# A change to a kernel

A Trainium2 kernel in raw Bass. Each change is traced through the code before it is run; then its result is given, and at the end why.

## The inputs

From the reference program:

~~~python
D_MODEL = 2048
BATCH = 1
SEQ = 512
DEPTH = 1
HEAD_DIM = 128
HEADS_PER_GROUP = 4
DILATED_GROUPS = ((128, 1), (512, 4), (2048, 16))
N_ATTN_HEADS = HEADS_PER_GROUP * len(DILATED_GROUPS)
ATTN_WIDTH = N_ATTN_HEADS * HEAD_DIM
ATTN_OUT_WIDTH = HEADS_PER_GROUP * HEAD_DIM
ATTN_BLOCK = 128
ROPE_THETA = 10000.0
CONV_CHANNELS = D_MODEL // 2
CONV_WIDTH = 31
N_BRANCHES = 2
IN_SPLITS = [ATTN_WIDTH, 2 * ATTN_WIDTH, 3 * ATTN_WIDTH, 3 * ATTN_WIDTH + 2 * CONV_CHANNELS]
IN_COLS = 3 * ATTN_WIDTH + 2 * CONV_CHANNELS + N_BRANCHES * D_MODEL
PEER_HEADS = 8
PEER_N_KEYS = 128
PEER_N_EXPERTS = PEER_N_KEYS * PEER_N_KEYS
PEER_QUERY_DIM = 256
PEER_HALF = PEER_QUERY_DIM // 2
PEER_TOPK = 16
PEER_CHUNK = 128
NORM_EPS = 1e-6
MASK_VALUE = -1e30
kernel_name = 'hybrid_dilated_conformer_peer_block'
_drawn_inputs = setup_inputs
def setup_inputs(seed: int = 0) -> dict:
    key = jax.random.key(seed)
    ks = jax.random.split(key, 20)
    f32 = jnp.float32
    D = D_MODEL
    nrm = lambda k, shape, scale: jax.random.normal(k, shape, f32) * scale
    return {
        'x': nrm(ks[0], (BATCH, SEQ, D), 1.0),
        'c': nrm(ks[1], (BATCH, D), 1.0),
        'positions': (jnp.arange(SEQ, dtype=jnp.int32)[None, :]
                      + jax.random.randint(ks[2], (BATCH, 1), 0, 4096, dtype=jnp.int32)),
        'ada_w': nrm(ks[3], (DEPTH, D, 6 * D), 0.5 * D ** -0.5),
        'ada_b': nrm(ks[4], (DEPTH, 6 * D), 0.01),
        'norm_gains': 1.0 + nrm(ks[5], (DEPTH, 4, D), 0.05),
        'w_in': nrm(ks[6], (DEPTH, D, IN_COLS), D ** -0.5),
        'w_attn_o': nrm(ks[7], (DEPTH, ATTN_OUT_WIDTH, D), ATTN_OUT_WIDTH ** -0.5),
        'conv_w': nrm(ks[8], (DEPTH, CONV_WIDTH, 1, CONV_CHANNELS), CONV_WIDTH ** -0.5),
        'conv_b': nrm(ks[9], (DEPTH, CONV_CHANNELS), 0.01),
        'conv_ln_g': 1.0 + nrm(ks[10], (DEPTH, CONV_CHANNELS), 0.05),
        'conv_ln_b': nrm(ks[11], (DEPTH, CONV_CHANNELS), 0.01),
        'w_conv_o': nrm(ks[12], (DEPTH, CONV_CHANNELS, D), CONV_CHANNELS ** -0.5),
        'w_out': nrm(ks[13], (DEPTH, D, D), D ** -0.5),
        'peer_w_q': nrm(ks[14], (DEPTH, D, PEER_HEADS * PEER_QUERY_DIM), D ** -0.5),
        'peer_sub_keys': nrm(ks[15], (DEPTH, PEER_HEADS, 2, PEER_N_KEYS, PEER_HALF), PEER_HALF ** -0.5),
        'peer_down': nrm(ks[16], (DEPTH, PEER_N_EXPERTS, D), D ** -0.5),
        'peer_up': nrm(ks[17], (DEPTH, PEER_N_EXPERTS, D), (PEER_HEADS * PEER_TOPK) ** -0.5),
    }
def setup_inputs(seed=0):
    import zlib
    import numpy as np
    out = dict(_drawn_inputs(seed))
    spreads = {}
    factors = {'conv_ln_b': 3.607}
    for name, (base, spread) in spreads.items():
        noise = np.random.default_rng([zlib.crc32(name.encode()), seed]).standard_normal(out[name].shape)
        drawn = base * np.exp(spread * noise) if base else spread * noise
        out[name] = __import__('jax').numpy.asarray(drawn.astype(out[name].dtype))
    for name, factor in factors.items():
        out[name] = (out[name] * factor).astype(out[name].dtype)
    return out
~~~

## The kernel

This version passes the check below. Parts that the changes do not touch are left out, as marked.

~~~python
import concourse.bass as bass
from concourse import mybir
from contextlib import ExitStack
import itertools
D = 2048
S = 512
P = 128
DH = 128
HG = 4
NG = 3
DILATIONS = (1, 4, 16)
AW = NG * HG * DH
CC = D // 2
CW = 31
CO = CC // P
PH = 8
TK = 16
KT = D // P
TT = S // P
NT = 512
EPS = 1e-6
SCALE = float(DH) ** -0.5
MASK = -1e30
LOWEST = -3.4028235e38
GLU0 = 3 * AW
# ... lines 26 to 32 stand in the diff
UP_LAG = 22
WIDE = 208
END = BLOCKS + 64
C_ID = 0
C_ONE = C_ID + P
C_SEL = C_ONE + P
C_INV = C_SEL + P
C_SGN = C_INV + 1
C_EPS = C_SGN + 1
C_IOTA = C_EPS + 1
C_M0 = C_IOTA + TK
C_M1 = C_M0 + TT * 2 * P
C_M2 = C_M1 + P
C_END = C_M2 + P
S_C = 0
S_ADAB = S_C + KT
S_GAIN = S_ADAB + 6 * KT
S_CB = S_GAIN + 4 * KT
S_LG = S_CB + CO
# ... lines 52 to 76 left out
                v += 4
            else:
                a += 4
    return done, act, dve
DONE, ATOOK, VTOOK = tail_counts()
def chunk_ends():
    out, plain = [], 0
    for c in range(len(STAGES)):
        for kind, i, k in tail_groups(c):
            for _ in range(k - 1):
                plain += 1
                out.append((False, plain))
            if k:
                out.append((True, DONE[c, kind, i] + 4))
    return out
ENDS = chunk_ends()
LAST = len(STAGES) - 1
TAIL_END = DONE[LAST, "sc", 3] + 4
# ... lines 95 to 102 stand in the diff
    assert len(out) == len(ENDS) - ALONE
    return out
def reached(chunks):
    return PACE[chunks - 1 - ALONE] if chunks > ALONE else 0
PACE = block_pace()
def slot_table(count, *spans):
    table, fills, last = [], {}, {}
    for b in range(count):
        at, slots = max(span for span in spans if span[0] <= b)
        s = (b - at) % slots
        table.append((s, fills.get(s, 0), last.get(s)))
        fills[s] = fills.get(s, 0) + 1
        last[s] = b
    return table
# ... lines 117 to 124 stand in the diff
        on_dve |= {(5 + 3 * g, 2), (5 + 3 * g, 3), (6 + 3 * g, 0), (6 + 3 * g, 1), (6 + 3 * g, 2)}
    count, n = {}, [0, 0]
    for chunk in itertools.product(range(13), range(4)):
        n[chunk in on_dve] += 1
        count[chunk] = n[chunk in on_dve]
    return on_dve, count
LOW_ON_DVE, LOW_COUNT = low_counts()
EARLY = (3, 4, 7, 10)
class Steps:
    def __init__(self, eng, sem):
        self.eng, self.sem, self.n = eng, sem, 0
    def did(self, ins):
        ins.then_inc(self.sem, 1)
        self.n += 1
        return self.n
    def seen(self, value):
        self.eng.wait_ge(self.sem, value)
    def link(self, ins):
        self.seen(self.did(ins))
def block_kernel(nc, x, ada_w, w_in, w_attn_o, w_conv_o, w_out, w_q, down, up, keysT, pos, small, const, out):
# ... lines 145 to 152 left out
    with ctx:
        def sem(name):
            return ctx.enter_context(nc.semaphore(name))
        FRONT = 112
        front = ctx.enter_context(nc.sbuf_tensor("front", [P, FRONT * 256], fp32))
# ... lines 158 to 160 left out
        ps = psum[:, :].rearrange("p (b n) -> p b n", b=8)
        KB = 256
        def view(kb, *dims):
            size = 1
            for d in dims:
                size *= d
            where, start = (front, int(kb * KB)) if kb < FRONT else (back, int(kb * KB) - FRONT * KB)
            a = where[:, start:start + size]
            if len(dims) == 2:
                return a.rearrange("p (a b) -> p a b", a=dims[0])
            if len(dims) == 3:
                return a.rearrange("p (a b c) -> p a b c", a=dims[0], b=dims[1])
            return a
# ... lines 174 to 185 left out
        junk0 = view(32, D)
        xt = view(112, TT, D)
# ... lines 188 to 211 left out
        csil = view(201.5, KT)
# ... lines 213 to 219 left out
        conv_sum = [view(203.5 + 2 * b, S) for b in range(2)]
        stats = view(203.5, TT, NG, 2 * HG)
        coef = view(204, TT, NG, HG)
        stat_m = view(204.3, TT, HG)
        stat_d = view(204.5, TT, HG)
        ident = cst[:, C_ID:C_ID + P]
        ones = cst[:, C_ONE:C_ONE + P]
        same = cst[:, C_SEL:C_SEL + P]
        mask0 = cst[:, C_M0:C_M0 + TT * 2 * P].rearrange("p (b k) -> p b k", b=TT)
        mask1 = [None, cst[:, C_M1:C_M1 + P], cst[:, C_M2:C_M2 + P]]
        inv_freq = cst[:, C_INV:C_INV + 1]
        sgn = cst[:, C_SGN:C_SGN + 1]
        eps = cst[:, C_EPS:C_EPS + 1]
        iota = cst[:, C_IOTA:C_IOTA + TK]
        sc_w = sml[:, S_CW:S_CW + CO * CW].rearrange("p (c j) -> p c j", c=CO)
        gain = sml[:, S_GAIN:S_GAIN + 4 * KT].rearrange("p (g k) -> p g k", g=4)
        adab = sml[:, S_ADAB:S_ADAB + 6 * KT].rearrange("p (g k) -> p g k", g=6)
        tring = [view(kb, 4, NT) for kb in T_KB]
# ... lines 238 to 244 stand in the diff
        keys = [view(104, KT, P), view(169, KT, P)]
        sc = [view(kb, KT, P) for kb in (169, 144, 152, 144)]
        row = view(191, S - P)
        h2r = view(177, D)
        diag = view(24, 32, 32)
        g3r = view(28, NT)
        zs = view(30, NT)
        d_row = [view(kb, D) for kb in D_KB]
        u_row = [view(kb, D) for kb in U_KB]
        M = 193 + C_M0 / KB
        hot = view(M, 4 * TK, TK)
        idx4 = view(M + 4, 2, P).bitcast(u32)
        cand = view(202.5, 2, TK * TK)
        gate4 = view(204.5, 2, P)
        gate = view(205.5, PH, TK)
        v12 = view(206, HG, TK)
        i12 = view(206.25, HG, TK).bitcast(u32)
        i12f = view(206.5, HG, TK)
        picked = view(206.75, 2, 2, TK)
        pair = view(207, 2, 2, TK).bitcast(u32)
        pairf = view(207.25, 2 * 2 * TK)
        top = view(207.5, 2, TK)
        topi = view(207.625, 2, TK).bitcast(u32)
        den = view(202.4, 2)
        rden = view(202.42, 2)
        zq = view(202.44, 4)
        pre = view(202.1, 2, TK)
        gel = view(202.225, 2, TK)
        actv = view(201.5, 2, TK)
        scr_o = nc.dram_tensor("attn_parts", [NG, S, OW], fp32, kind="Internal").ap()
        consts_in = sem("consts_in")
        pos_in = sem("pos_in")
        x_in = [sem(f"x_in{t}") for t in range(TT)]
        ada_in = [sem(f"ada_in{s}") for s in range(4)]
# ... lines 279 to 285 stand in the diff
        early_done = sem("early_done")
        early_read = sem("early_read")
        w_in_sem = [sem(f"w_in{s}") for s in range(4)]
        w_used = sem("w_used")
        w_high_done, w_low_done, w_low_dve = sem("w_high_done"), sem("w_low_done"), sem("w_low_dve")
        h_high = sem("h_high")
        csil_ready = sem("csil_ready")
        xn_ready = sem("xn_ready")
        std_ready = sem("std_ready")
        xT_done = sem("xT_done")
        modT_done = sem("modT_done")
        ab_ready = sem("ab_ready")
        hT_ready = sem("hT_ready")
        angle_ready = sem("angle_ready")
        trig_ready = sem("trig_ready")
        proj_done = sem("proj_done")
        sig_ready = sem("sig_ready")
        glu_ready = sem("glu_ready")
        rope_ready = sem("rope_ready")
# ... lines 305 to 331 left out
        h_joined = sem("h_joined")
        t_in = [sem(f"t_in{s}") for s in range(len(T_KB))]
# ... lines 334 to 353 left out
        g3_done = sem("g3_done")
        g3_ready = sem("g3_ready")
# ... lines 356 to 372 left out
        def _(sp):
            def ada_load(q):
                for i in range(4):
                    for j in range(2):
                        n = 8 * q + 2 * i + j
                        if n >= 4:
                            sp.wait_ge((ada_used, ada_summed)[j], n // 2 - 1)
                        c0 = (1 - j) * D + q * NT
                        nc.sync.dma_start(first_ada[n % 4], ada_w[i * NT:(i + 1) * NT, c0:c0 + NT]
# ... lines 382 to 385 left out
            def early_load(G, half):
                phase = EARLY.index(G)
                j, q = phase // 2, 2 * (phase % 2) + half
                for i in range(4):
                    n = 8 * phase + 4 * half + i
                    if n >= 4:
                        sp.wait_ge(early_used, n - 3)
                    nc.sync.dma_start(early_ada[phase][i], ada_w[i * NT:(i + 1) * NT, (2 + j) * D + q * NT:(2 + j) * D + (q + 1) * NT]
                                      .rearrange("(k p) c -> p k c", p=P)).then_inc(early_in[i], 16)
            def w_load(c0, G):
                for s in range(4):
                    if G - 1 in EARLY and s == 0:
                        if G - 1 == EARLY[1]:
                            sp.wait_ge(glu_ready, 8)
                        if G - 1 > EARLY[1]:
                            heads = HG * ((G - 5) // 3)
                            sp.wait_ge(pv_done, heads)
                            sp.wait_ge(z_ready, heads)
                        early_load(G - 1, 0)
                    if s < 3:
                        sp.wait_ge(w_used, 3 * (G - 1) + s + 1)
                    else:
                        sp.wait_ge(proj_done, 4 * G)
                    chunk(s, c0)
                    if G - 1 in EARLY and s == 0:
                        early_load(G - 1, 1)
            for q in range(4):
                ada_load(q)
                chunk(q, GLU0 + CC)
            w_load(GLU0, 1)
            w_load(GLU0 + CC + NT, 2)
            w_load(GLU0 + NT, 3)
            for g in range(NG):
                for part in range(3):
                    w_load(g * NT + part * AW, 4 + 3 * g + part)
            at = 0
# ... lines 422 to 427 stand in the diff
                nc.sync.dma_start(dst[s], src).then_inc(t_in[s], 16)
                at += 1
            def rows(w, r0, n, c0):
                put([r[:, 0:n // P, :] for r in tring], w[r0:r0 + n, c0:c0 + NT].rearrange("(k p) c -> p k c", p=P))
            def stores(J):
                sp.wait_ge(out_ready, J + 1)
                r0 = 32 * J
                for c in range(4):
                    nc.sync.dma_start(out[r0:r0 + 32, c * NT:(c + 1) * NT], zs[32 * c:32 * c + 32, :]).then_inc(out_stored, 16)
            stored = 0
            def behind():
                nonlocal stored
                while 32 * stored + 62 <= reached(at - 7):
                    stores(stored)
                    stored += 1
            sp.wait_ge(proj_done, 52)
            nc.sync.dma_start(keys[0].rearrange("p k c -> p (k c)"), keysT).then_inc(keys_in, 16)
            for c, (kind, t0, n) in enumerate(STAGES):
                if kind == "mix":
                    for cg in range(4):
# ... lines 448 to 450 left out
                        for s in range(4):
                            rows(w_in, s * NT, NT, GATE0 + D + cg * NT)
# ... lines 453 to 459 left out
                else:
                    if NTH[c] == 1:
                        sp.wait_ge(routed, 4)
# ... lines 463 to 473 left out
                            behind()
            for J in range(stored, GROUPS):
                stores(J)
            sp.wait_ge(out_stored, 64 * GROUPS)
        @block.gpsimd
        def _(pool):
            def low(G, s):
                pool.wait_ge(w_high_done, 4 * G + s + 1)
                nc.gpsimd.tensor_tensor(wl[s], ring[s], wh[s % 2].bitcast(fp32), ALU.subtract).then_inc(w_low_done, 1)
            for s in range(4):
                low(0, s)
                for k in range(4 * s, 4 * s + 4):
                    pool.wait_ge(h_high, k + 1)
                    nc.gpsimd.tensor_tensor(x_low[:, k, :], h_tmp[k % 2], x_high[:, k, :].bitcast(fp32),
                                            ALU.subtract).then_inc(hT_ready, 1)
            for G in range(1, 13):
                for s in range(4):
                    if (G, s) not in LOW_ON_DVE:
# ... lines 492 to 501 stand in the diff
                    out=row_, out_offset=None, in_=table[:, :],
                    in_offset=bass.IndirectOffsetOnAxis(ap=idx4[:, t % 2, c:c + 1], axis=0),
                ).then_inc(into, 16)
            pool.wait_ge(ada2_used, 2 * KT)
            for i in range(BLOCKS + UP_LAG):
                if i < BLOCKS:
                    s, _, prev = D_SLOT[i]
                    if i % 128 < 32 and i % 8 == 0:
                        pool.wait_ge(routed, 4 * (i // 128) + i % 128 // 8 + 1)
                    if prev is not None:
                        pool.wait_ge(dots_done, prev + 1)
                    if i == WIDE:
                        pool.wait_ge(g_done, TAIL_END)
                    gather(down, d_row[s], i, d_in[s])
                b = i - UP_LAG
                if b >= 0:
                    s, _, prev = U_SLOT[b]
                    if prev is not None:
# ... lines 520 to 524 left out
        def _(pe):
# ... lines 526 to 534 left out
            def columns(bank, at, sums, count):
                for k in range(count):
                    ins = mm(ps[:, bank, at + k:at + k + 1], sums[:, k * P:(k + 1) * P], ones[:, 0:1], True, True)
# ... lines 538 to 584 left out
            def shift_rows(q, i):
# ... lines 586 to 589 left out
                for kk in range(4):
                    ins = mm(ps[32 * kk:32 * kk + 32, 3, :], csil[:, 4 * i + kk:4 * i + kk + 1].to_broadcast([P, 32]),
# ... lines 592 to 697 left out
            def modulation_columns(j):
# ... lines 699 to 702 left out
                pe.wait_ge(ada2_used, KT * (j - 1))
                columns(7, KT * j, acc[j % 2], KT).then_inc(adaT_done, 1)
            def g3_rows():
                pe.wait_ge(modc_ready, 3)
                for kb in range(4):
                    for c in range(4):
                        ins = mm(ps[32 * c:32 * c + 32, 7, kb * P:(kb + 1) * P],
                                 modc[:, 3, 4 * c + kb:4 * c + kb + 1].to_broadcast([P, 32]), ident, True, True)
                ins.then_inc(g3_done, 1)
            def h2_quarter(J, i):
                if i or J:
                    pe.wait_ge(h2r_ready, 4 * J + i)
                else:
                    pe.wait_ge(g3_ready, 1)
# ... lines 717 to 762 left out
            def chunk_in():
                s, fills, _ = T_SLOT[chunk_at]
# ... lines 765 to 792 left out
            def mix(c):
                _, t0, n = STAGES[c]
                for cg in range(4):
                    if cg:
                        group(4, 4, hT, plain, t0, n, dve_took, VTOOK[c, "co", cg - 1])
                    elif c == 0:
                        pe.wait_ge(h_joined, 1)
                        group(4, 4, hT, plain, t0, n, None, 0)
                        ln_squares()
                    else:
                        pe.wait_ge(h_joined, 4)
# ... lines 804 to 818 left out
            def rest(c):
# ... lines 820 to 833 left out
                    elif i == 0:
                        group(4, 4, mixT, mix_at, t0, n, act_took, ATOOK[c - 1, "sc", 3], before)
                    else:
                        group(4, 4, mixT, mix_at, t0, n, act_took, ATOOK[c, "out", i - 1], before)
                    if r == 0 and i == 0:
                        modulation_columns(3)
                pe.wait_ge(act_took, ATOOK[c, "out", 3] + 4)
                squares(sqt, 4, False, True).then_inc(ss_done, 1)
                for t in range(n // P):
                    x_t = x_row[chunk_in()]
                    for m in range(4):
                        if t:
                            pe.wait_ge(dve_took, VTOOK[c, "x", t - 1] + m + 1)
                        for k in range(4):
                            ins = nc.tensor.transpose(ps[:, m, k * P:(k + 1) * P], x_t[:, (4 * m + k) * P:(4 * m + k + 1) * P], ident)
                        ins.then_inc(g_done, 1)
                    chunk_at += 1
                for kk in range(8):
                    pe.wait_ge(sq2_ready, 8 * r + kk + 1)
# ... lines 853 to 858 stand in the diff
                    def scores():
                        for m in range(4):
                            pe.wait_ge(act_took, ATOOK[c, "q", i] + m + 1)
                            for t in range(n // P):
                                ins = mm(ps[:, m, t * P:(t + 1) * P], sqt[:, m, t * P:(t + 1) * P], keys[min(r, 1)][:, 4 * i + m, :], True, True)
                            ins.then_inc(g_done, 1)
                    if i == 0:
                        group(4, 4, hT, plain, t0, n, dve_took, VTOOK[c, "x", n // P - 1], None, scores)
# ... lines 867 to 874 stand in the diff
                    rest(c)
            retrieve(END)
        @block.scalar
        def _(act):
            st = Steps(act, act_step)
            A = nc.scalar.activation
            nc.scalar.dma_start(sml, small).then_inc(consts_in, 16)
            nc.scalar.dma_start(cst, const).then_inc(consts_in, 16)
            nc.scalar.dma_start(cosT.bitcast(i32), pos[0:1, :].to_broadcast([P, S])).then_inc(pos_in, 16)
            for t in range(TT):
                nc.scalar.dma_start(xt[:, t, :], x[t * P:(t + 1) * P, :]).then_inc(x_in[t], 16)
            act.wait_ge(consts_in, 32)
            A(csil, sml[:, S_C:S_C + KT], ACT.Silu).then_inc(csil_ready, 1)
            for t in range(TT):
                act.wait_ge(x_in[t], 16)
                st.link(A(junk0, xt[:, t, :], ACT.Square, accum_out=ssq[:, t:t + 1]))
            A(std[:, 0:TT], ssq[:, 0:TT], ACT.Sqrt, scale=1.0 / D, bias=eps).then_inc(std_ready, 1)
            act.wait_ge(angle_ready, 1)
            A(sinT, rt1, ACT.Sin).then_inc(trig_ready, 1)
            A(cosT, rt2, ACT.Sin).then_inc(trig_ready, 1)
            def first_high(G, s):
# ... lines 896 to 901 left out
                A(wh[s % 2], ring[s], ACT.Copy).then_inc(w_high_done, 1)
            for q in range(4):
                first_high(0, q)
                act.wait_ge(ab_ready, q + 1)
                for k in range(4 * q, 4 * q + 4):
# ... lines 907 to 909 left out
                    st.link(A(h_tmp[k % 2], ps[:, k % 3, :], ACT.Identity, scale=colA[:, k:k + 1], bias=colB[:, k:k + 1]))
                    A(x_high[:, k, :], h_tmp[k % 2], ACT.Copy).then_inc(h_high, 1)
            for i in range(2):
                first_high(2 * i + 1, 0)
                for m in range(4):
# ... lines 915 to 917 left out
                    A(sig[:, m, :], ps[:, 4 + m, :], ACT.Sigmoid).then_inc(sig_ready, 1)
# ... lines 919 to 926 left out
            for g in range(NG):
# ... lines 928 to 931 left out
                for t in range(TT):
# ... lines 933 to 935 left out
                    A(v_sb[:, t, :], ps[:, 4 + t, :], ACT.Copy).then_inc(v_ready, 1)
                if more:
                    first_high(7 + 3 * g, 1)
                def exps(h):
                    H = HG * g + h
                    act.wait_ge(centred, H + 1)
                    A(sm[h % 2][:, :, W0:], sm[h % 2][:, :, W0:], ACT.Exp).then_inc(p_ready, 1)
                exps(0)
                for h in range(HG):
# ... lines 945 to 949 left out
                    if g == 0:
                        A(probT[h % 2][:, 1:, :], T_[:, 1:, :], ACT.Copy).then_inc(pT_ready, 1)
                    else:
                        odd = T_.rearrange("p (b two) k -> p b two k", two=2)[:, :, 1, :]
                        A(probT[h % 2].rearrange("p (b two) k -> p b two k", two=2)[:, :, 1, :], odd, ACT.Copy).then_inc(pT_ready, 1)
# ... lines 955 to 959 left out
                    A(o_sb[:, :, h * DH:(h + 1) * DH], ps[:, 6 + h % 2, :].rearrange("p (b d) -> p b d", b=TT), ACT.Copy).then_inc(o_ready, 1)
# ... lines 961 to 977 left out
            A(coef, coef, ACT.Exp).then_inc(gexp_ready, 1)
            for c in range(CO):
                act.wait_ge(ln_centred, c + 1)
                A(sq[:, c, :], cv[:, c, :], ACT.Square).then_inc(ln_sq, 1)
            def conv_activation():
                act.wait_ge(ln_var, 1)
                A(ln_std, ln_std, ACT.Sqrt).then_inc(ln_std_ready, 1)
                for c in range(CO):
                    act.wait_ge(ln_norm, c + 1)
                    A(cv[:, c, :], cv[:, c, :], ACT.Silu, scale=sml[:, S_LG + c:S_LG + c + 1],
                      bias=sml[:, S_LB + c:S_LB + c + 1]).then_inc(convT_ready, 1)
            def attention_turned(t):
                act.wait_ge(attnT_done, t + 1)
                A(attnT[:, :, t * P:(t + 1) * P], ps[:, 4 + t % 2, :].rearrange("p (h d) -> p h d", h=HG), ACT.Copy).then_inc(attnT_ready, 1)
            def gate_exp(t, n):
                act.wait_ge(gap2_ready, 4 * t + n + 1)
                g_ = gate[:, 2 * n:2 * n + 2, :]
                A(g_, g_, ACT.Exp).then_inc(exp2_ready, 1)
            def h2_quarters(J):
                for i in range(4):
# ... lines 998 to 1000 left out
                    A(h2r[:, i * NT:(i + 1) * NT], ps[:, 7, :], ACT.Copy).then_inc(h2r_ready, 1)
            def unit_gelu(n):
                act.wait_ge(dots_done, 16 * (n + 1))
                A(gel[:, n % 2, :], pre[:, n % 2, :], ACT.Gelu).then_inc(gelu_ready, 1)
            def block_weights(b):
# ... lines 1006 to 1010 left out
                A(diag[:, b % 32, :], same[:, 0:32], ACT.Copy, scale=actv[:, n % 2, b % 16:b % 16 + 1]).then_inc(diag_ready, 1)
            def z_squares(J):
# ... lines 1013 to 1015 left out
                A(ps[:, 7, :], ps[:, 4 + J % 2, :], ACT.Square, accum_out=zq[:, 0:1]).then_inc(zsq_ready, 1)
            def z_std(J):
                act.wait_ge(zss_done, J + 1)
                A(zq[:, 1:2], ps[:, 7, 0:1], ACT.Sqrt, scale=1.0 / D, bias=eps).then_inc(zstd_ready, 1)
            pos_ = 0
            def retrieve(upto):
                nonlocal pos_
                while pos_ < upto:
# ... lines 1024 to 1039 left out
                    if t == TT - 1 and b % 128 >= 44 and (b % 128 - 44) % 24 == 0 and n < 4:
                        gate_exp(t, n)
# ... lines 1042 to 1047 left out
            def mix(c):
                _, t0, n = STAGES[c]
                tok = slice(t0, t0 + n)
                for cg in range(4):
                    passed(3)
                    for m in range(4):
                        act.wait_ge(g_done, DONE[c, "ga", cg] + m + 1)
                        A(mixT[:, mix_at(4 * cg + m), tok], ps[:, m, 0:n], ACT.Sigmoid).then_inc(act_took, 1)
# ... lines 1056 to 1058 left out
                    for m in range(4):
# ... lines 1060 to 1064 left out
                        A(sgc[:, m, 0:n], ps[:, m, 0:n], ACT.Sigmoid).then_inc(act_took, 1)
# ... lines 1066 to 1069 left out
            def rest(c):
                (_, t0, n), r = STAGES[c], NTH[c]
                tok = slice(t0, t0 + n)
                for i in range(4):
                    passed(3)
                    for m in range(4):
                        act.wait_ge(g_done, DONE[c, "out", i] + m + 1)
                        A(hT[:, 4 * i + m, tok], ps[:, m, 0:n], ACT.Copy)
                        if i == 0 and m == 0 and STAGES[c - 1][0] == "mix":
                            act.wait_ge(mix_ready, 16 * (NTH[c - 1] + 1))
                        if i and m == 0:
                            act.wait_ge(sqs_used, 10 * r + i)
                        A(sqt[:, m, 0:n], ps[:, m, 0:n], ACT.Square).then_inc(act_took, 1)
                    passed(1)
                act.wait_ge(ss_done, 2 * r + 1)
                A(row[:, 0:n], ps[:, 6, 0:n], ACT.Sqrt, scale=1.0 / D, bias=eps).then_inc(std2_ready, 1)
                act.wait_ge(dve_took, VTOOK[c, "x", n // P - 1] + 4)
                for kk in range(8):
                    if kk >= 2:
                        act.wait_ge(sqs_used, 10 * r + 3 + kk - 1)
                    A(sqt[:, 2 * (kk % 2):2 * (kk % 2) + 2, 0:n], mixT[:, 2 * kk:2 * kk + 2, tok], ACT.Square).then_inc(sq2_ready, 1)
                act.wait_ge(ss_done, 2 * r + 2)
                A(row[:, 0:n], ps[:, 6, 0:n], ACT.Sqrt, scale=1.0 / D, bias=eps).then_inc(std2_ready, 1)
                passed(n // P)
# ... lines 1094 to 1099 stand in the diff
                        act.wait_ge(g_done, DONE[c, "q", i] + m + 1)
                        if m == 0 and i:
                            act.wait_ge(g_done, DONE[c, "sc", i - 1] + 4)
                        A(sqt[:, m, 0:n], ps[:, m, 0:n], ACT.Copy).then_inc(act_took, 1)
                    for m in range(4):
                        act.wait_ge(g_done, DONE[c, "sc", i] + m + 1)
                        for t in range(t0 // P, (t0 + n) // P):
# ... lines 1107 to 1119 stand in the diff
                    rest(c)
            retrieve(END)
        @block.vector
        def _(dve):
            st = Steps(dve, dve_step)
            V = nc.vector
            dve.wait_ge(consts_in, 32)
            dve.wait_ge(pos_in, 16)
            st.link(V.tensor_copy(rt1, cosT.bitcast(i32)))
            st.link(V.tensor_scalar(rt1, rt1, inv_freq, None, ALU.mult))
            st.link(V.tensor_scalar(rt2, rt1, 1.0 / TWO_PI, ROUND, ALU.mult, ALU.add))
            st.link(V.tensor_scalar(rt2, rt2, ROUND, None, ALU.subtract))
            for c in (PI_C1, PI_C2, PI_C3):
                st.link(V.scalar_tensor_tensor(rt1, rt2, -c, rt1, ALU.mult, ALU.add))
            st.link(V.tensor_scalar(rt2, rt1, TWO_PI / 4, None, ALU.add))
            st.link(V.tensor_scalar(cosT, rt2, TWO_PI / 2, -TWO_PI, ALU.is_gt, ALU.mult))
            st.link(V.tensor_tensor(rt2, rt2, cosT, ALU.add))
            st.link(V.tensor_scalar(rt1, rt1, PI, -PI, ALU.min, ALU.max))
# ... lines 1138 to 1144 left out
            for q in range(4):
                for i in range(4):
                    n = 8 * q + 2 * i
                    dve.wait_ge(ada_in[n % 4], 16 * (n // 4 + 1))
                    for kk in range(4):
                        total, part = first_sum[0], first_ada[n % 4][:, kk, :]
                        weight = csil[:, 4 * i + kk:4 * i + kk + 1]
                        if i == 0 and kk == 0:
                            ins = V.tensor_scalar(total, part, weight, None, ALU.mult)
                        else:
# ... lines 1155 to 1158 left out
                            ins = V.scalar_tensor_tensor(total, part, weight, total, ALU.mult, ALU.add)
# ... lines 1160 to 1169 left out
                st.link(V.tensor_tensor(colA[:, ks], ps[:, 3, 0:4], adab[:, 1, ks], ALU.add))
                st.link(V.scalar_tensor_tensor(colA[:, ks], colA[:, ks], 1.0, gain[:, 0, ks], ALU.add, ALU.mult))
                V.tensor_tensor(colB[:, ks], ps[:, 3, 4:8], adab[:, 0, ks], ALU.add).then_inc(ab_ready, 1)
# ... lines 1173 to 1178 left out
            def conv_pair(c0, lows, early=None):
# ... lines 1180 to 1182 left out
                for j in range(1, CW):
                    for c in (c0, c0 + 1):
                        total, tap, src = conv_sum[c - c0], sc_w[:, c, j:j + 1], u[:, c, j:j + S]
                        if j == 1:
                            last[c] = st.did(V.tensor_scalar(total, src, tap, sml[:, S_CB + c:S_CB + c + 1], ALU.mult, ALU.add))
                        else:
                            st.seen(last[c])
                            last[c] = st.did(V.scalar_tensor_tensor(total, src, tap, total, ALU.mult, ALU.add))
# ... lines 1191 to 1194 left out
                for c in (c0, c0 + 1):
                    st.seen(last[c])
                    V.scalar_tensor_tensor(cv[:, c, :], cv[:, c, :], sc_w[:, c, 0:1], conv_sum[c - c0],
                                           ALU.mult, ALU.add).then_inc(conv_ready, 1)
            def early_condition(G):
                phase = EARLY.index(G)
                for half in range(2):
# ... lines 1202 to 1205 left out
                    for i in range(4):
                        n = 8 * phase + 4 * half + i
                        dve.wait_ge(early_in[i], 16 * (n // 4 + 1))
                        for k in range(4):
                            part, weight = early_ada[phase][i][:, k, :], csil[:, 4 * i + k:4 * i + k + 1]
# ... lines 1211 to 1213 left out
                            else:
# ... lines 1215 to 1218 left out
                                ins = V.scalar_tensor_tensor(total, part, weight, total, ALU.mult, ALU.add)
# ... lines 1220 to 1223 left out
            def early_modulation(G, bank):
# ... lines 1225 to 1227 left out
                V.tensor_tensor(modc[:, j, ks], ps[:, bank, 0:8], adab[:, 2 + j, ks], ALU.add).then_inc(early_read, 1)
# ... lines 1229 to 1238 left out
            def rope(dst, g, h, bank, n):
# ... lines 1240 to 1246 left out
                if dil == 1:
                    ins = V.tensor_tensor(o, rt1, rt2, ALU.add)
                else:
                    ins = V.tensor_tensor(o.rearrange("p (r l) -> p l r", r=TT), rt1.rearrange("p (l r) -> p l r", r=TT),
                                          rt2.rearrange("p (l r) -> p l r", r=TT), ALU.add)
# ... lines 1252 to 1254 left out
            for g in range(NG):
# ... lines 1256 to 1266 left out
                for h in range(HG):
# ... lines 1268 to 1274 left out
                    V.scalar_tensor_tensor(part, S_[:, :, W0:], SCALE, m_, ALU.mult, ALU.add).then_inc(s_read, 1)
# ... lines 1276 to 1282 left out
                    V.tensor_reduce(o_sb[:, :, HG * DH + HG + h], part, AX, ALU.add).then_inc(z_ready, 1)
            dve.wait_ge(proj_done, 52)
            tokens0 = slice(0, P)
            V.tensor_tensor(hT[:, :, tokens0], x_high[:, :, tokens0].bitcast(fp32), x_low[:, :, tokens0].bitcast(fp32),
                            ALU.add).then_inc(h_joined, 1)
            dve.wait_ge(lnsum_done, 1)
            for c in range(CO):
                V.scalar_tensor_tensor(cv[:, c, :], ps[:, 7, :], -1.0 / CC, cv[:, c, :], ALU.mult, ALU.add).then_inc(ln_centred, 1)
            for t in range(1, TT):
                tokens_t = slice(t * P, (t + 1) * P)
                V.tensor_tensor(hT[:, :, tokens_t], x_high[:, :, tokens_t].bitcast(fp32), x_low[:, :, tokens_t].bitcast(fp32),
                                ALU.add).then_inc(h_joined, 1)
# ... lines 1295 to 1303 left out
            st.link(V.tensor_tensor(stat_d, zz_[:, :, 0, :], zz_[:, :, 1, :], ALU.add))
            st.link(V.tensor_tensor(stat_d, stat_d, zz_[:, :, 2, :], ALU.add))
# ... lines 1306 to 1310 left out
            V.tensor_scalar(ln_std, ps[:, 7, :], 1.0 / CC, EPS, ALU.mult, ALU.add).then_inc(ln_var, 1)
# ... lines 1312 to 1315 left out
            for t in range(TT):
                dve.wait_ge(og_in[t], 16)
                for g in range(NG):
                    for h in range(HG):
# ... lines 1320 to 1324 left out
                        else:
                            dve.wait_ge(og_used, HG * (NG * t + g - 1) + h + 1)
                            ins = V.scalar_tensor_tensor(dst, part, cf, dst, ALU.mult, ALU.add)
                        ins.then_inc(og_used, 1)
            def modulation(j):
                if j < 2:
                    dve.wait_ge(early_read, len(EARLY))
                else:
                    dve.wait_ge(adaT_done, j - 1)
                    ins = V.tensor_tensor(modc[:, j, :], ps[:, 7, KT * j:KT * (j + 1)], adab[:, 2 + j, :], ALU.add)
                if j == 1:
                    return
                if j == 3:
                    st.link(ins)
                if j in (0, 3):
                    ins = V.tensor_tensor(modc[:, j, :], modc[:, j, :], gain[:, 1 if j == 0 else 3, :], ALU.mult)
                elif j == 2:
                    st.link(ins)
                    ins = V.scalar_tensor_tensor(modc[:, 2, :], modc[:, 2, :], 1.0, gain[:, 2, :], ALU.add, ALU.mult)
                ins.then_inc(modc_ready, 1)
# ... lines 1345 to 1356 stand in the diff
                    st.did(V.max(vals[:, i, 0:8], src[:, i, :]))
                st.seen(st.n)
                for i in range(count):
                    st.did(V.max_index(inds[:, i, 0:8], vals[:, i, 0:8], src[:, i, :]))
                st.seen(st.n)
            def next8(vals, inds, src, count):
                for i in range(count):
                    st.did(V.match_replace(src[:, i, :], vals[:, i, 0:8], src[:, i, :], LOWEST))
                st.seen(st.n)
                for i in range(count):
                    st.did(V.max(vals[:, i, 8:16], src[:, i, :]))
                st.seen(st.n)
                for i in range(count):
                    st.did(V.max_index(inds[:, i, 8:16], vals[:, i, 8:16], src[:, i, :]))
                st.seen(st.n)
            def in_blocks(buf, t, j, s, n):
                at = 32 * j + 8 * n
                return buf[32 * s:32 * s + 32, t % 2, at:at + 8].rearrange("p (h q) -> p h q", h=2)
            def route(t, n, step):
# ... lines 1376 to 1381 left out
                elif step == 2:
                    st.did(V.tensor_copy(i12f, i12))
                    for hh in range(2):
                        a_ = v12[:, 2 * hh, :].unsqueeze(2).to_broadcast([P, TK, TK])
                        b_ = v12[:, 2 * hh + 1, :].unsqueeze(1).to_broadcast([P, TK, TK])
                        st.did(V.tensor_tensor(cand[:, hh, :].rearrange("p (a b) -> p a b", a=TK), a_, b_, ALU.add))
# ... lines 1388 to 1396 left out
                elif step == 4:
# ... lines 1398 to 1401 left out
                    st.link(V.tensor_reduce(picked.rearrange("p h b s -> p (h b s)"), hot, AX, ALU.add))
                else:
                    for j in range(4):
                        for s in range(4):
                            rows = picked[32 * j:32 * j + 32].rearrange("p h b (q s) -> p h b q s", s=4)
                            ins = V.scalar_tensor_tensor(in_blocks(idx4, t, j, s, n), rows[:, :, 0, :, s], float(P),
                                                         rows[:, :, 1, :, s], ALU.mult, ALU.add)
                    ins.then_inc(routed, 1)
            def gates(t, n):
                dve.wait_ge(exp2_ready, 4 * t + n + 1)
                g_ = gate[:, 2 * n:2 * n + 2, :]
                st.link(V.tensor_reduce(den, g_, AX, ALU.add))
                st.link(V.reciprocal(rden, den))
                for j in range(4):
                    for s in range(4):
                        rows = g_[32 * j:32 * j + 32].rearrange("p h (q s) -> p h q s", s=4)
                        ins = V.tensor_tensor(in_blocks(gate4, t, j, s, n), rows[:, :, :, s],
                                              rden[32 * j:32 * j + 32].unsqueeze(2).to_broadcast([32, 2, 4]), ALU.mult)
                ins.then_inc(gate_ready, 1)
            def dot(b):
# ... lines 1422 to 1425 left out
                V.tensor_tensor_reduce(d_row[s], d_row[s], h2r, 1.0, 0.0, ALU.mult, ALU.add,
                                       pre[:, b // 16 % 2, b % 16:b % 16 + 1]).then_inc(dots_done, 1)
            def unit_act(n):
# ... lines 1429 to 1432 left out
                at = 16 * (n % 8)
                V.tensor_tensor(actv[:, n % 2, :], gel[:, n % 2, :], gate4[:, n // 8 % 2, at:at + 16], ALU.mult).then_inc(act_ready, 1)
            def finish(J):
# ... lines 1436 to 1438 left out
                else:
                    dve.wait_ge(g3_ready, 1)
                st.link(V.reciprocal(zq[:, 2:3], zq[:, 1:2]))
                V.scalar_tensor_tensor(zs, ps[:, 4 + J % 2, :], zq[:, 2:3], g3r, ALU.mult, ALU.mult).then_inc(z_read, 1)
                dve.wait_ge(z_read, J + 1)
                dve.wait_ge(x2r_done, J + 1)
                V.tensor_tensor(zs, zs, ps[:, 7, :], ALU.add).then_inc(out_ready, 1)
            pos_ = 0
            def retrieve(upto):
                nonlocal pos_
                while pos_ < upto:
# ... lines 1450 to 1459 left out
                    if t == TT - 1 and b % 128 >= 28 and n < 4:
# ... lines 1461 to 1463 left out
                        if step == 20:
                            gates(t, n)
# ... lines 1466 to 1471 left out
            def mix(c):
                _, t0, n = STAGES[c]
                tok = slice(t0, t0 + n)
                for cg in range(4):
# ... lines 1476 to 1490 left out
                    for m in range(4):
                        dve.wait_ge(dve_took, VTOOK[c, "co", cg] + m + 1)
                        mixed = mixT[:, mix_at(4 * cg + m), tok]
                        V.tensor_tensor(mixed, mixed, sgc[:, m, 0:n], ALU.add).then_inc(mix_ready, 1)
# ... lines 1495 to 1504 left out
            def rest(c):
# ... lines 1506 to 1515 left out
                for t in range(n // P):
                    tokens_t = slice(t0 + t * P, t0 + (t + 1) * P)
                    for m in range(4):
                        dve.wait_ge(g_done, DONE[c, "x", t] + m + 1)
                        for k in range(4):
                            ins = V.scalar_tensor_tensor(mixT[:, 4 * m + k, tokens_t], hT[:, 4 * m + k, tokens_t],
                                                         modc[:, 0, 4 * m + k:4 * m + k + 1], ps[:, m, k * P:(k + 1) * P],
                                                         ALU.mult, ALU.add)
                        ins.then_inc(dve_took, 1)
                passed(n // P)
                dve.wait_ge(std2_ready, 2 * r + 2)
                dve.wait_ge(dve_took, VTOOK[c, "x", n // P - 1] + 4)
                st.link(V.reciprocal(row[:, 0:n], row[:, 0:n]))
                for i in range(4):
                    V.tensor_tensor(hT[:, 4 * i:4 * i + 4, tok], mixT[:, 4 * i:4 * i + 4, tok],
                                    row[:, 0:n].unsqueeze(1).to_broadcast(wide), ALU.mult).then_inc(h2n_ready, 1)
                for i in range(4):
                    passed(4)
# ... lines 1534 to 1542 stand in the diff
                else:
                    rest(c)
            retrieve(END)
_OUT = ((1, S, D), "float32")
def constants():
    import numpy as np
    c = np.zeros((P, C_END), np.float32)
    c[:, C_ID:C_ID + P] = np.eye(P)
    c[:, C_ONE:C_ONE + P] = 1.0
    c[:, C_SEL:C_SEL + P] = np.arange(P)[:, None] % 32 == np.arange(P)[None, :] % 32
    q = np.arange(P)[:, None]
    k = np.arange(P)[None, :]
    m0 = np.zeros((P, TT, 2 * P), np.float32)
    m0[:, :, :P] = np.where(k >= q, 0.0, MASK)[:, None, :]
    m0[:, 0, :P] = MASK
    m0[:, :, P:] = np.where(k <= q, 0.0, MASK)[:, None, :]
    c[:, C_M0:C_M0 + TT * 2 * P] = m0.reshape(P, -1)
    c[:, C_M1:C_M1 + P] = np.where(k <= q, 0.0, MASK)
    c[:, C_M2:C_M2 + P] = np.where((k <= q) & (k % 4 == q % 4), 0.0, MASK)
# ... lines 1562 to 1567 left out
def kernel(x, c, positions, ada_w, ada_b, norm_gains, w_in, w_attn_o, conv_w, conv_b, conv_ln_g, conv_ln_b,
# ... lines 1569 to 1579 left out
    ins = {
        "x": np.asarray(x)[0], "ada_w": np.asarray(ada_w)[0], "w_in": np.asarray(w_in)[0],
# ... lines 1582 to 1590 left out
    out = nc.dram_tensor("out_0", (S, D), mybir.dt.float32, kind="ExternalOutput").ap()
    block_kernel(nc, *args, out)
    r = run_bass_kernel_spmd(nc, [arrays], core_ids=[0])
    return r.results[0]["out_0"].reshape(1, S, D)
~~~

## The check

Each version is built for the chip and then run in the instruction-level simulator with its race detector on. The run must end, and the outputs must be finite and agree with the reference within bounds. A version can fail by a data race, a semaphore race, a deadlock, NaN or inf, wrong values, a read of memory that it has not written, or a refusal by the build. The simulator fills memory that was never written with NaN and refuses most reads of bytes that still belong to an earlier tile.

## Change 1, to the kernel above

~~~diff
--- before.py
+++ after.py
@@ -26,7 +26,7 @@
 GATE0 = GLU0 + 2 * CC
 STAGES = (("mix", 0, P), ("rest", 0, P), ("mix", P, S - P), ("rest", P, P), ("rest", 2 * P, S - 2 * P))
 NTH = [sum(k == kind for k, _, _ in STAGES[:c]) for c, (kind, _, _) in enumerate(STAGES)]
-FIRST = 2
+FIRST = 1
 GROUPS = TT * 4
 BLOCKS = GROUPS * 32
 LAG = 24
@@ -95,8 +95,10 @@
 def tail_chunks(c):
     return sum(k for _, _, k in tail_groups(c))
 ALONE = sum(tail_chunks(c) for c in range(FIRST))
+DEEP = sum(tail_chunks(c) for c in range(2))
 def block_pace():
-    out = [(i + 1) * 100 // 48 for i in range(48)] + [101 + i for i in range(16)] + [118]
+    out = [0] * 25 + [8] * 4 + [16] * 4
+    out += [16 + (i + 1) * 84 // 48 for i in range(48)] + [101 + i for i in range(16)] + [118]
     out += [120, 123, 126, 128] + [128 + 8 * min(i, 2) for i in (1, 2, 3) for _ in range(4)]
     out += [144 + 3 * (i + 1) // 2 for i in range(16)] + [172, 176]
     out += [176 + 3 * (i + 1) // 2 for i in range(16)]
@@ -117,8 +119,8 @@
 D_KB, U_KB = (64, 72, 80, 160, 0, 8), (88, 96, 104, 16, 169)
 D_SLOT = slot_table(BLOCKS, (0, 3), (128, 4), (WIDE, len(D_KB)))
 U_SLOT = slot_table(BLOCKS, (0, 3), (WIDE, len(U_KB)))
-T_KB = (0, 8, 16, 24, 96)
-T_SLOT = slot_table(len(ENDS), (0, len(T_KB)), (ALONE, 3))
+T_KB = (0, 8, 16, 88, 96)
+T_SLOT = slot_table(len(ENDS), (0, len(T_KB)), (DEEP, 3))
 def low_counts():
     on_dve = {(2, 2), (2, 3), (3, 0), (3, 1)}
     for g in range(NG):
@@ -238,7 +240,7 @@
         x_row = [view(kb, D) for kb in T_KB]
         hT = view(32, KT, S)
         mixT = view(112, KT, S)
-        ada_ring = [view(64 + 8 * s, D) for s in range(4)]
+        ada_ring = [view(64 + 8 * s, D) for s in range(3)]
         acc = [view(169 + 8 * s, D) for s in range(2)]
         sgc = view(185, HG, S)
         sqt = view(185, HG, S - P)
@@ -279,7 +281,7 @@
         ada_used = sem("ada_used")
         ada_summed = sem("ada_summed")
         shift_copied = sem("shift_copied")
-        ada2_in = [sem(f"ada2_in{s}") for s in range(4)]
+        ada2_in = [sem(f"ada2_in{s}") for s in range(3)]
         ada2_used = sem("ada2_used")
         early_in = [sem(f"early_in{s}") for s in range(4)]
         early_used = sem("early_used")
@@ -422,6 +424,8 @@
             def put(dst, src):
                 nonlocal at
                 s, _, prev = T_SLOT[at]
+                if at == 3:
+                    sp.wait_ge(h_joined, 4)
                 if prev is not None:
                     whole, value = ENDS[prev]
                     sp.wait_ge(g_done if whole else t_used, value)
@@ -492,10 +496,10 @@
                         low(G, s)
             pool.wait_ge(h_joined, 4)
             for n in range(2 * KT):
-                if n >= 4:
-                    pool.wait_ge(ada2_used, n - 3)
+                if n >= 3:
+                    pool.wait_ge(ada2_used, n - 2)
                 j, i = 2 + n // KT, n % KT
-                nc.gpsimd.dma_start(ada_ring[n % 4], ada_w[i * P:(i + 1) * P, (2 + j) * D:(3 + j) * D]).then_inc(ada2_in[n % 4], 16)
+                nc.gpsimd.dma_start(ada_ring[n % 3], ada_w[i * P:(i + 1) * P, (2 + j) * D:(3 + j) * D]).then_inc(ada2_in[n % 3], 16)
             def gather(table, row_, b, into):
                 t, c = b // 128, b % 128
                 nc.gpsimd.indirect_dma_start(
@@ -853,6 +857,8 @@
                     ins = squares(sqt[:, 2 * (kk % 2):2 * (kk % 2) + 2, :], 2, kk == 0, kk == 7)
                     ins.then_inc(sqs_used if kk < 7 else ss_done, 1)
                 retrieve(reached(chunk_at))
+                if r == 0:
+                    g3_rows()
                 pe.wait_ge(h2_ready, KT * (r + 1))
                 pe.wait_ge(keys_in, 16 if r == 0 else 32)
                 for i in range(4):
@@ -867,8 +873,6 @@
                     else:
                         group(4, 4, hT, plain, t0, n, act_took, ATOOK[c, "sc", i - 1], None, scores)
             for c, (kind, _, _) in enumerate(STAGES):
-                if c == FIRST:
-                    g3_rows()
                 if kind == "mix":
                     mix(c)
                 else:
@@ -1094,6 +1098,9 @@
                 for k in range(KT):
                     act.wait_ge(h2n_ready, 4 * r + k // 4 + 1)
                     A(hT[:, k, tok], hT[:, k, tok], ACT.Identity, scale=modc[:, 2, k:k + 1], bias=modc[:, 1, k:k + 1]).then_inc(h2_ready, 1)
+                if r == 0:
+                    act.wait_ge(g3_done, 1)
+                    A(g3r, ps[:, 7, :], ACT.Copy).then_inc(g3_ready, 1)
                 for i in range(4):
                     passed(3)
                     for m in range(4):
@@ -1107,13 +1114,11 @@
                             ins = A(sc[t][:, 4 * i + m, :], ps[:, m, t * P - t0:(t + 1) * P - t0], ACT.Copy)
                         ins.then_inc(act_took, 1)
                     passed(1)
-                    if i:
+                    if r and i:
                         gate_exp(r, i - 1)
-                gate_exp(r, 3)
+                for i in (range(3, 4) if r else range(4)):
+                    gate_exp(r, i)
             for c, (kind, _, _) in enumerate(STAGES):
-                if c == FIRST:
-                    act.wait_ge(g3_done, 1)
-                    A(g3r, ps[:, 7, :], ACT.Copy).then_inc(g3_ready, 1)
                 if kind == "mix":
                     mix(c)
                 else:
@@ -1345,12 +1350,12 @@
             def condition(j, first, last):
                 for i in range(first, last):
                     n = KT * (j - 2) + i
-                    dve.wait_ge(ada2_in[n % 4], 16 * (n // 4 + 1))
+                    dve.wait_ge(ada2_in[n % 3], 16 * (n // 3 + 1))
                     if i == 0:
-                        ins = V.tensor_scalar(acc[j % 2], ada_ring[n % 4], csil[:, 0:1], None, ALU.mult)
+                        ins = V.tensor_scalar(acc[j % 2], ada_ring[n % 3], csil[:, 0:1], None, ALU.mult)
                     else:
                         dve.wait_ge(ada2_used, n)
-                        ins = V.scalar_tensor_tensor(acc[j % 2], ada_ring[n % 4], csil[:, i:i + 1], acc[j % 2], ALU.mult, ALU.add)
+                        ins = V.scalar_tensor_tensor(acc[j % 2], ada_ring[n % 3], csil[:, i:i + 1], acc[j % 2], ALU.mult, ALU.add)
                     ins.then_inc(ada2_used, 1)
             def first8(vals, inds, src, count):
                 for i in range(count):
@@ -1534,9 +1539,10 @@
                     dve.wait_ge(act_took, ATOOK[c, "sc", i] + 4)
                     for step in range(6):
                         route(r, i, step)
-                    if i:
+                    if r and i:
                         gates(r, i - 1)
-                gates(r, 3)
+                for i in (range(3, 4) if r else range(4)):
+                    gates(r, i)
             for c, (kind, _, _) in enumerate(STAGES):
                 if kind == "mix":
                     mix(c)
~~~

### Trace

1. Hunks in order.
 - `FIRST` 2→1: moves `ALONE`.
 - New `DEEP`, plus a new head of `block_pace`: 25 zeros, four 8s, four 16s, then 48 entries from 17 to 100.
 - `T_KB` slot 3 goes from 24 to 88. The switch to three slots is at `DEEP`.
 - `ada_ring` and `ada2_in` go from 4 to 3, with the Pool loop and `condition` to match.
 - `put` gains `sp.wait_ge(h_joined, 4)` at chunk 3.
 - `g3_rows()` and the ScalarE copy into `g3r` (PSUM bank 7) move into `rest` at r == 0.
 - `gate_exp` and `gates` for r == 0 run after all four query groups.

2. Does the pace list still meet `assert len(out) == len(ENDS) - ALONE`? Stage 1 is `("rest", 0, P)`. It has four "out" groups of 4 chunks, one x chunk and four "q" groups of 4, so 33. The new head is 25+4+4 = 33. The old list has 48 for stage 2, then 16, then `[118]`, then 4+12, which is the same 33 for stage 3; stage 4 has 16, 2 and 16. The forms agree. The values run 0, 8, 16, 17, 19, 21 up to 100, then 101, so they are monotone.

3. Which chunks start retrieval? The 25 zeros cover out (16), x (1), q0 and q1 (8). q2's chunks reach 8 and q3's reach 16. VectorE does `passed(4)` for q2 after routing 0 and 1, and dots 0..7 need gathers 0..7. Pool asks at i=0 for `routed` 1 and at i=8 for `routed` 2. Before q3's `passed(4)` routing 2 is done, and dots 8..15 need only 2. At i=16 Pool asks for 3, after gathers 0..15 are already issued. Gather 3 waits for `dots_done` 1 and gather 15 for `dots_done` 13, each a dot whose own row is loaded. No cycle appears there.

4. Bank 7 and `g3r`. PE runs `g3_rows()` after the squares and before `pe.wait_ge(h2_ready, KT)`. Its only wait is `modc_ready` 3. The increments come from `modulation(j)` for j=0, 2 and 3; j=1 returns early. `modulation_columns(3)` is issued by PE in `rest` at i == 0. VectorE's call of `modulation(3)` stands in omitted lines. Its printed reading of bank 7 ends before `modc_ready`, so PE cannot overwrite columns still being read. ScalarE waits for `g3_done` after its 16 `h2_ready` increments, and PE did not need those to issue `g3_rows`. The first `h2_quarter` waits for `g3_ready` 1, so ScalarE's read of bank 7 precedes the next PE write. The call site of `modulation(3)` cannot be checked from the printed lines. The tail of VectorE's `rest` shows none, and every printed condition puts the columns early in stage 1.

5. Memory for `g3r`: view(28, NT) is 28..30. The old T slot 3 covered 24..32 and would be live in stage 1. The new list 0, 8, 16, 88, 96 leaves 24..32 free, so no streamed chunk lands on `g3r`.

6. Slot 3 at 88..96. The old `ada_ring[3]` was there, filled only after `pool.wait_ge(h_joined, 4)`. The new ring covers 64..88 exactly. The new SP wait for `h_joined` 4 puts the first fill after the reads of the joined operands, as the Pool wait did. Can this wait hang? VectorE's third to fourth joins need `lnsum_done` 1 and nothing from chunk 3 in printed code. PE's `mix` does `group(...)` and then `ln_squares()`. The sum itself is separate, but its place is omitted. VectorE does the joins before any wait on the squares, so only a sum placed after the group would close a cycle; nothing printed puts it there.

7. `u_row[0]` is 88 and `u_row[1]` is 96, both T slots for chunks below `DEEP`. First up gather: i=22, b=0. Before it, Pool handles down gather 22, slot 1, previous 19, and waits for `dots_done` 20. Stage 1's pace ends at 16, so dot 19 comes in stage 2. VectorE by then has passed `act_took` for "sc" 3, which follows PE's `g_done` for the last stage 1 chunk. The chain PE → ScalarE → VectorE → Pool orders the overwrite. Chunks from `DEEP` use 0, 8 and 16 only. `u_row[2]` at 104 covers `keys[0]`, whose stage 1 score matmuls are behind the same chain.

8. Down rows 64, 72 and 80 equal the three ring slots. `pool.wait_ge(ada2_used, 2 * KT)` demands 32 before gather 0, which is every ring read.

9. Ring counts. Load n=3 waits for `ada2_used` 1, the read of n=0; n=17 waits for 15, the read of n=14; n=31 waits for 29, the read of n=28. Reader: n=3 waits on `ada2_in[0]` for 32 and n=31 on `ada2_in[1]` for 16·11 = 176, its eleventh fill. One load per semaphore is in flight, which meets the Trainium skill's DMA page rule that only the full 16 per transfer proves arrival.

10. `h2r` is 177..185, now written in stage 1. `acc[1]` shares those bytes. Its reader is `columns(7, 48, acc[1], KT)`; after it come `adaT_done`, `modulation(3)`, `modc_ready`, `g3_rows` and `g3_ready`, then the quarter and ScalarE's copy. `sc[0]` is 169..177 and ends where `h2r` starts. `sqt` starts at 185. `keys[1]` at 169 waits for `routed` 4.

11. Small tiles. `pre` is floats 51737..51769, `gel` follows up to 51801, `den` is at 51814, `zq` at 51824, `cand` from 51840. Dots writing `pre` while routing writes `cand` do not meet. `actv` shares `csil`'s bytes, but all 32 condition steps precede any gather.

12. Deferred gates. ScalarE for r=0 runs `gate_exp(0, 0..3)`, waiting for `gap2_ready` 1..4, all from `route` calls. VectorE then runs `gates(0, 0..3)` on `exp2_ready` 1..4. The per-pair slices `gate[:, 2n:2n+2]` are disjoint, so delay loses nothing. For r of 1 or 2, pairs 0..2 follow the next group and `range(3, 4)` gives the last, as before. Does retrieval need gates sooner? `unit_act(0)` needs the first gelu, thus dot 15. If its omitted call fell at a position below 16 VectorE would stick, but `LAG` of 24 and the 16-block unit leave it for stage 2.

13. ScalarE, PE and VectorE in q2: ScalarE has finished q1's score copies when it enters `passed(3)` and serves `h2_quarters(0)`. PE issues the quarters inside q2 chunks, whose group waits on those same q1 copies. VectorE's dots wait on both. Progress holds.

14. Weighing: no printed line yields a race or bad count. The riskiest new access is the gather into `u_row[0]` over the streamed slot at 88, closed by `pool.wait_ge(dots_done, prev + 1)` with value 20. Residual risk is a hang through omitted call sites (`modulation(3)`, `lnsum_done`, `unit_act`). The forecast is that the version passes.

Verdict before the run: it passes the check (chance of passing: 78 in 100).

### Result

The version passed the check. It also gave the right result on a Trainium2 chip.

## Why change 1 passed

A near version failed with a data race:

~~~text
RaceCondition: Single-core race (core 0)
READ(x_low_51) without proper synchronization with prior op WRITE(front) that updates t_in3 to 16, but this READ only waited on t_in3 >= 0. The prior op is SDMA packets on HWDGE queue of SP (qSPDynamicHW) engines 0,1,2,3,4,5,6,7,8,9,10,11,12,13,14,15 (#120 on engine 0).
Prior Instruction I-286 :  SP DMACopy out=[dt.float32@front_set+22528:[[28672, 128], [512, 4], [1, 512]]] in=[dt.float32@in_w_in_set+16521728:[[10752, 128], [1376256, 4], [1, 512]]] queue=qSPDynamicHW mode=Copy oob_is_err=True cce_op=AluOpType.bypass single_packet=False ant_dge_precooked=True  update:S[t_in3]+=16
[cut]
~~~

From that version to this one:

~~~diff
--- before.py
+++ after.py
@@ -425,4 +425,6 @@
                 nonlocal at
                 s, _, prev = T_SLOT[at]
+                if at == 3:
+                    sp.wait_ge(h_joined, 4)
                 if prev is not None:
                     whole, value = ENDS[prev]
~~~

The easiest break is the first fill of T slot 3. `T_KB = (0, 8, 16, 88, 96)` moves it from 24 to 88, onto memory that VectorE still reads when it joins `x_high` and `x_low` into `hT`. SP's earlier `sp.wait_ge(proj_done, 52)` covers the projection matmuls but not those joins, which come after `dve.wait_ge(proj_done, 52)`. The new `if at == 3: sp.wait_ge(h_joined, 4)` makes the fill wait for all four joins, whose increments ride on the reading instructions.

The near version lacks only that wait. Its message names a write at `front_set+22528`, and 22528 / 256 = 88, updating `t_in3`, against `READ(x_low_51)`. The reader is likely one of the four joins, since the part of the message shown prints no reader instruction. The message supplies the race and the code supplies the fix.

In the kernel before the change, slot 3 lay at 24, and the old fourth `ada_ring` buffer at 88 was filled only after `pool.wait_ge(h_joined, 4)`. Moving a T slot there put a different queue on those bytes, and Pool's wait does not hold SP. The added wait could instead have hung the kernel, because PE's first mix group needs chunk 3; the passing run shows that `lnsum_done` does not depend on that group.

The trace in hindsight. The forecast was right. Step 6 decided it: it tied the new SP wait to the joins and to slot 3 at 88, the place where the near version raced. One detail there is incomplete: "third to fourth joins need `lnsum_done` 1" leaves out the second. The loop `for t in range(1, TT)` stands after `dve.wait_ge(lnsum_done, 1)`, so the second, third and fourth need it. Step 14 named the gather into `u_row[0]` as the riskiest access; the near run points to the fill of step 6. The result settles the doubts about a hang through the unprinted places of `modulation(3)`, the `lnsum_done` increment and `unit_act`. Steps 3, 4, 6, 12 and 13 leaned on those or other left-out lines.

To carry over. When a streaming slot is moved onto memory that another queue used to fill, check that the new issuing queue itself waits for the last reader of the old contents, and that this wait does not depend on the chunk being held back.
